# A change to a kernel

A Trainium2 kernel in raw Bass. Each change is traced through the code before it is run; then its result is given, and at the end why.

## The inputs

From the reference program:

~~~python
D_MODEL = 1024
BATCH = 1
SEQ = 256
DEPTH = 1
DEC_BATCH = 1
DEC_SEQ = 512
PAST_LEN = 128
GRID_W = 64
D_MIX = D_MODEL
D_ATTN = D_MIX // 2
D_CONV = D_MIX - D_ATTN
HEAD_DIM = 64
N_HEADS = D_ATTN // HEAD_DIM
NA_ROWS_MAX = 8
NA_COLS = 16
CONV_WIDTH = 31
N_GROUPS = 4
EXPERTS_PER_GROUP = 8
N_EXPERTS = N_GROUPS * EXPERTS_PER_GROUP
TOP_K = 2
D_EXPERT = D_MODEL // 2
MOE_BLOCK = 128
EPS = 1e-6
D_IN = 3 * D_ATTN + 2 * D_CONV
kernel_name = 'hymba_natten_conformer_hmoe_encoder'
_drawn_inputs = setup_inputs
def setup_inputs(seed: int = 0) -> dict:
    key = jax.random.key(seed)
    ks = jax.random.split(key, 24)
    f32 = jnp.float32
    nrm = lambda k, s, sc: jax.random.normal(k, s, f32) * sc
    return {
        'x_prompt': nrm(ks[0], (BATCH, SEQ, D_MODEL), 1.0),
        'x_sample': nrm(ks[1], (DEC_BATCH, DEC_SEQ, D_MODEL), 1.0),
        'norm1_g': 1.0 + nrm(ks[2], (DEPTH, D_MODEL), 0.02),
        'w_in': nrm(ks[3], (DEPTH, D_MODEL, D_IN), D_MODEL ** -0.5),
        'rpb': nrm(ks[4], (DEPTH, N_HEADS, 2 * NA_ROWS_MAX - 1, 2 * NA_COLS - 1), 0.1),
        'attn_out_g': 1.0 + nrm(ks[5], (DEPTH, D_ATTN), 0.02),
        'conv_w': nrm(ks[6], (DEPTH, CONV_WIDTH, D_CONV), CONV_WIDTH ** -0.5),
        'conv_b': nrm(ks[7], (DEPTH, D_CONV), 0.02),
        'conv_ln_g': 1.0 + nrm(ks[8], (DEPTH, D_CONV), 0.02),
        'conv_ln_b': nrm(ks[9], (DEPTH, D_CONV), 0.02),
        'conv_out_g': 1.0 + nrm(ks[10], (DEPTH, D_CONV), 0.02),
        'w_out': nrm(ks[11], (DEPTH, D_MIX, D_MODEL), D_MIX ** -0.5),
        'norm2_g': 1.0 + nrm(ks[12], (DEPTH, D_MODEL), 0.02),
        'w_group': nrm(ks[13], (DEPTH, D_MODEL, N_GROUPS), D_MODEL ** -0.5),
        'b_group': nrm(ks[14], (DEPTH, N_GROUPS), 0.01),
        'w_expert': nrm(ks[15], (DEPTH, N_GROUPS, D_MODEL, EXPERTS_PER_GROUP), D_MODEL ** -0.5),
        'b_expert': nrm(ks[16], (DEPTH, N_GROUPS, EXPERTS_PER_GROUP), 0.01),
        'w_e_gate': nrm(ks[17], (DEPTH, N_EXPERTS, D_MODEL, D_EXPERT), D_MODEL ** -0.5),
        'w_e_up': nrm(ks[18], (DEPTH, N_EXPERTS, D_MODEL, D_EXPERT), D_MODEL ** -0.5),
        'w_e_down': nrm(ks[19], (DEPTH, N_EXPERTS, D_EXPERT, D_MODEL), D_EXPERT ** -0.5),
        'final_g': 1.0 + nrm(ks[20], (D_MODEL,), 0.02),
    }
def setup_inputs(seed=0):
    import zlib
    import numpy as np
    out = dict(_drawn_inputs(seed))
    spreads = {}
    factors = {'conv_ln_g': 2.76,
     'conv_out_g': 2.671,
     'b_group': 15.766,
     'b_expert': 15.764,
     'final_g': 8.711,
     'attn_out_g': 4.898,
     'conv_ln_b': 5.516,
     'norm2_g': 3.916}
    for name, (base, spread) in spreads.items():
        noise = np.random.default_rng([zlib.crc32(name.encode()), seed]).standard_normal(out[name].shape)
        drawn = base * np.exp(spread * noise) if base else spread * noise
        out[name] = __import__('jax').numpy.asarray(drawn.astype(out[name].dtype))
    for name, factor in factors.items():
        out[name] = (out[name] * factor).astype(out[name].dtype)
    return out
~~~

## The kernel

This version passes the check below. Parts that the changes do not touch are left out, as marked.

~~~python
from contextlib import ExitStack
import numpy as np
import concourse.bass as bass
from concourse import mybir
ALU = mybir.AluOpType
ACT = mybir.ActivationFunctionType
F32 = mybir.dt.float32
F32R = mybir.dt.float32r
I32 = mybir.dt.int32
U32 = mybir.dt.uint32
AX = mybir.AxisListType
P = 128
D = 1024
KD = D // P
GRID = 64
LS, LP = 512, 256
T = LS + LP
NT = T // P
NTS = LS // P
SAMPLE, PROMPT = slice(0, LS), slice(LS, T)
RS, RP = LS // GRID, LP // GRID
H, DH = 8, 64
# ... lines 23 to 25 left out
HALO = TAPS // 2
# ... lines 27 to 40 left out
BLK = 32
QS = P // BLK
MAXB = 2 * T // BLK + E
NR = G + E
# ... lines 45 to 49 left out
NB = MAXB + 2
# ... lines 51 to 66 left out
NVEC = V_GO + KD
CHUNKS = [('conv', 0), ('conv', 1), ('v', 0), ('conv', 2), ('v', 1), ('conv', 3), ('qk', 0), ('qk', 1), ('qk', 2), ('qk', 3)]
RUNS = 2 * len(CHUNKS)
PAIRS = H // 2
# ... lines 71 to 77 stand in the diff
W_OUT_FROM, W_OUT_AT = (0, 1, 1, 0), (0, 2, 1, 0)
OUT = [(n, t) for n in range(OUT_CHUNKS - 2) for t in X_BACK]
OUT += [(n, t) for ts in ((0, 1), (2,), (3,), (4, 5)) for n in range(OUT_CHUNKS - 2, OUT_CHUNKS) for t in ts]
# ... lines 81 to 90 stand in the diff
        return 3 * DA + P * i + (0 if sub else D - DA)
# ... lines 92 to 100 left out
COST = dict(part=1.42, narrow=1.47, first=2.93, ht=1.05, sc=0.65, tn=0.45, va=0.6, inv=1.42, mean=0.95, meanb=1.9, var=1.45, rows=1.0, rowsb=0.6, ssc=1.45, asum=1.45,
# ... lines 102 to 117 left out
TURN_BANKS = ((4, 5), (0, 1), (4, 5), (0, 1), (4, 5), (0, 1))
# ... lines 119 to 125 left out
    work, before = {}, {}
    def add(name, after, cost=None):
        work[name] = (COST[name[0]] if cost is None else cost, {d for d in after if d is not None})
    def in_line(name, after, cost=None, line=None):
        key = line or name[0]
        add(name, list(after) + [before.get(key)], cost)
        before[key] = name
# ... lines 133 to 226 left out
        after = [("wlo", n)]
# ... lines 228 to 251 left out
    same = [r for r in range(run % 2, run, 2) if (r in EARLY_RUNS) == (run in EARLY_RUNS)]
# ... lines 253 to 261 left out
    for name, (_, after) in work.items():
# ... lines 263 to 266 left out
        engine, at = ENGINE[name[0]], 8.8 if name[0] == "strip" else 0.0
# ... lines 268 to 275 left out
        now, engine = min((max(free[e], min(waiting.values())), e) for e, waiting in ready.items() if waiting)
# ... lines 277 to 292 left out
    at, n = {}, 0
# ... lines 294 to 319 left out
def encoder(nc, x_prompt, x_sample, norm1, w_in, rpb, vectors, w_out, norm2, router_w, router_b,
            w_gate, w_up, w_down, final_g, y_prompt, y_sample):
    strips = nc.dram_tensor("strips", (H, STRIPS), F32, kind="Internal").ap()
    h_rows = nc.dram_tensor("h_rows", (QS * T, D // QS), F32, kind="Internal").ap()
    results = nc.dram_tensor("results", (2 * QS * T, D // QS), F32, kind="Internal").ap()
    h_whole, results_whole = (a.rearrange("(r s) d -> r (s d)", s=QS) for a in (h_rows, results))
# ... lines 326 to 331 left out
    with ExitStack() as ctx:
        def sb(name, shape, dt=F32):
            return ctx.enter_context(nc.sbuf_tensor(name, shape, dt))
        def sem(name):
            return ctx.enter_context(nc.semaphore(name))
# ... lines 337 to 365 left out
        with ExitStack() as middle:
            conv_hi = middle.enter_context(nc.sbuf_tensor("conv_hi", [P, JC, T], F32R))[:]
            middle.enter_context(nc.sbuf_tensor("between", [P, 2 * ZW + FW - JC * T], F32))
            conv_lo = middle.enter_context(nc.sbuf_tensor("conv_lo", [P, JC, T], F32R))[:]
# ... lines 370 to 394 left out
        taken_at = [(slot2_gu if t < 4 else slot2_dn)[:, 2 * (t % 4) * D:2 * (t % 4 + 1) * D].rearrange("p (j d) -> p j d", j=2)
# ... lines 396 to 398 left out
        QD = D // QS
        def next_of_block(n):
            nonlocal o
            o += n
            return big[:, o - n:o]
# ... lines 404 to 407 left out
        yb2 = [next_of_block(QD) for q in range(2)]
# ... lines 409 to 416 left out
        hots = sb("hots", [P, D])
        fin_g = hots[:]
        spare = sb("spare", [P, D])
        xr = spare[:, 0:QD].rearrange("p (k n) -> p k n", k=KD)
        parts_T = spare[:, 0:2 * P].rearrange("p (b n) -> p b n", b=2)
        both_halves = spare[:, 2 * P:2 * P + NR]
        once = sb("once", [P, NVEC + (KD + 1) * NR + KD + NT * NR])
        o = 0
        def next_of_once(n):
            nonlocal o
            o += n
            return once[:, o - n:o]
# ... lines 429 to 435 stand in the diff
        ones = sb("ones", [P, P])
# ... lines 437 to 445 left out
        ssf = sb("ssf", [P, NT]); rf = sb("rf", [P, NT])
# ... lines 447 to 464 left out
        before = hots[:, 0:SLOTS8 * E]
# ... lines 466 to 468 left out
        both = spare[:, D - SLOTS8 * E:D]
# ... lines 470 to 472 left out
        key, behind, at_place, from_place, row_of = (
            hots[0:n, 2 * NT * BLK + (NT + k) * E:2 * NT * BLK + (NT + k + 1) * E] for k, n in enumerate((P, E, E, E, E)))
        again = sb("again", [P, SLOTS8 * E]); silu_first = sb("silu_first", [P, 1]); sqrt_first = sb("sqrt_first", [P, 1])
        destf = sb("destf", [P, 2, NT])
        dest = sb("dest", [P, 2, NT], U32)
        lane = sb("lane", [P, P]); tile_at = sb("tile_at", [P, NT]); block_row = sb("block_row", [P, NB]); token = sb("token", [P, 2 * NT])
        lane_of = sb("lane_of", [P, 2, NT], U32)
        in_block = sb("in_block", [P, 2, NT]); block_at = sb("block_at", [P, 2, NT])
        row_hot = hots[:, 0:2 * NT * BLK].rearrange("p (a n) -> p a n", n=BLK)
# ... lines 482 to 487 stand in the diff
        next_hot = hots[:, 0:2 * NT * BLK].rearrange("p (e t n) -> p e t n", e=2, n=BLK)
        first_token, odd, odd_of = (t8[:].rearrange("p t e -> p (t e)")[:, 2 * NT * i:2 * NT * (i + 1)].rearrange("p (e t) -> p e t", e=2)
                                    for i in range(3))
        odd_of = odd_of.bitcast(U32)
        def summed(t):
            return ps[:, LATE_BANK[t]:LATE_BANK[t] + 2, :].rearrange("p a b -> p (a b)")
        def roots_by(t):
            return BY_POWER + 2 * (t + 1 - BY_POWER)
        late_hot = junk[:, 0:T].rearrange("p (t n) -> p t n", t=NT)
        row_tokens = sb("row_tokens", [P, NB]); late_token = sb("late_token", [P, 1]); late_over = sb("late_over", [P, 1])
        late_at = sb("late_at", [P, NT])
        o = (NT + 2) * D - 2 * NB
        nobody = next_of_block(NB)
        idx = next_of_block(NB).bitcast(U32)
        odd_quarter = sb("odd_quarter", [P, 1])
        late_scales = sb("late_scales", [P, 2, 2])
        o = AFTER_BLOCKS
        late_rows = next_of_block(2 * QD)
        root_of, root_block = rf[:], spare[:, QD + NB:QD + NB + NT * NB].rearrange("p (t n) -> p t n", n=NB)
        row_idx, second = nobody[:].bitcast(U32), spare[:, QD:QD + NB]
# ... lines 508 to 516 stand in the diff
        tile_in = [sem(f"tile_in{t}") for t in range(NT)]
# ... lines 518 to 529 left out
        bias_ready, zero_out, ssc_ready = sem("bias_ready"), sem("zero_out"), sem("ssc_ready")
# ... lines 531 to 552 left out
        h2_out, onehot_ready, idx_ps, idx_ready, idx_copied = (
            sem("h2_out"), sem("onehot_ready"), sem("idx_ps"), sem("idx_ready"), sem("idx_copied"))
# ... lines 555 to 558 left out
        xb_turned, xt_ready, y_done, y_evac = sem("xb_turned"), sem("xt_ready"), sem("y_done"), sem("y_evac")
        xb_in, y_out = ([sem(f"{what}{q}") for q in range(2)] for what in ("xb_in", "y_out"))
# ... lines 561 to 570 stand in the diff
        mean_ready = sem("mean_ready")
        sqf, rootf, fin_done, out_done = sem("sqf"), sem("rootf"), sem("fin_done"), sem("out_done")
        block = ctx.enter_context(nc.Block())
        def columns(g):
            return g // 2, (slice(LS, T) if g % 2 else slice(0, LS)), (LP if g % 2 else LS)
# ... lines 576 to 583 left out
        def logits(pe, t):
# ... lines 585 to 590 left out
            for k in range(KD):
                half = slice(64 * (k % 2), 64 * (k % 2) + NR)
# ... lines 593 to 598 left out
        def _(sp):
# ... lines 600 to 605 left out
            for t in range(NT):
                sp.dma_start(x[:, t, :], rows_of(x_prompt, x_sample, t)).then_inc(tile_in[t], 16)
# ... lines 608 to 747 left out
            sp.wait_ge(gates_ps, 1)
            sp.dma_start(fin_g, bass.AP(final_g.tensor, 0, [[0, P], [1, D]])).then_inc(norms_in, 16)
            sp.wait_ge(table_ready, 3)
            pairs = sp.value_load(table[0:1, 3 * E:3 * E + 1], min_val=(E - 7) // 2, max_val=MAXPAIRS)
# ... lines 752 to 760 stand in the diff
                sp.dma_start(rows_of(y_prompt, y_sample, t), taken_at[t][:, 0, :]).then_inc(out_done, 16)
            sp.wait_ge(out_done, 16 * NT)
        @block.gpsimd
        def _(pool):
            n_link = [0]
            def link(ins):
                n_link[0] += 1
                ins.then_inc(pch, 1)
                pool.wait_ge(pch, n_link[0])
# ... lines 770 to 784 left out
            nc.gpsimd.memset(again[:].rearrange("p (e t) -> p e t", t=SLOTS8)[:, :, 0:1], 0.0).then_inc(consts, 1)
# ... lines 786 to 811 left out
            for v, (R, nq, q0, k0, nk) in enumerate(VARIANTS):
                n = min(nk, 48 - k0)
                lo = mask[:, v, :].rearrange("p (r c) -> p r c", r=R)[:, :, 0:n]
                link(nc.gpsimd.affine_select(out=lo, in_=lo, compare_op=ALU.is_ge, fill=NEG,
                                             base=R * (k0 - q0 + 8) + R - 1, pattern=[[0, R], [R, n]],
# ... lines 817 to 819 left out
                nc.gpsimd.affine_select(out=hi, in_=hi, compare_op=ALU.is_ge, fill=NEG,
                                        base=R * (q0 - k0 + 7 - s), pattern=[[0, R], [-R, nk - s]],
# ... lines 822 to 828 stand in the diff
                    zero_rows(ZERO_AFTER[tuple(a[:2])], GROUP_AT[tuple(a[:2])])
# ... lines 830 to 847 left out
            def fetch(q):
                pool.indirect_dma_start(
                    out=xb2[q], out_offset=None, in_=h_rows,
                    in_offset=bass.IndirectOffsetOnAxis(ap=idx_of[q][:], axis=0),
                    bounds_check=QS * T - 1, oob_is_err=False).then_inc(xb_in[q], 16)
            def scales_column(b, q):
                nc.gpsimd.tensor_copy(scales_of[q][:].unsqueeze(2), row_scales[:, :, bass.ds(b, 1)]).then_inc(gate_copied, 1)
            def copy_targets(b, q):
                nc.gpsimd.tensor_copy(to_of[q][:], idx[:, bass.ds(b, 1)]).then_inc(to_copied, 1)
            def store_rows(b, q, copied=False):
                pool.wait_ge(y_evac, b + 2)
# ... lines 859 to 863 left out
                pool.indirect_dma_start(
                    out=results, out_offset=bass.IndirectOffsetOnAxis(ap=to_of[q][:], axis=0), in_=yb2[q], in_offset=None,
                    bounds_check=2 * QS * T - 1, oob_is_err=False).then_inc(y_out[q], 16)
            pool.wait_ge(zero_out, 16 * ZERO_TILES)
            pool.wait_ge(h2_out, 16 * NT)
            for q in range(2):
                pool.wait_ge(idx_ready, q + 1)
                fetch(q)
                pool.sem_inc(pool_passed, 1)
# ... lines 873 to 882 stand in the diff
            pairs = pool.value_load(table[0:1, 3 * E:3 * E + 1], min_val=(E - 7) // 2, max_val=MAXPAIRS)
            rest = pool.value_load(table[0:1, 3 * E + 1:3 * E + 2], min_val=2, max_val=3)
# ... lines 885 to 907 left out
            pool.wait_ge(tokens_out, 4)
            pool.wait_ge(xb_in[0], 16 * (pairs + rest) + 48)
            pool.sem_inc(pool_passed, 1)
            nc.gpsimd.tensor_copy(late_token[:], row_tokens[:, bass.ds(2 * pairs + rest + 4, 1)]).then_inc(late_copied, 1)
            pool.wait_ge(y_out[0], 16 * (pairs + rest + 1))
# ... lines 913 to 915 left out
            pool.wait_ge(gate_copied, 2 * pairs + rest + 5)
            pool.sem_inc(pool_passed, 1)
            pool.wait_ge(y_out[1], 16 * (pairs + 2))
            pool.wait_ge(y_out[0], 16 * (pairs + rest + 2))
            pool.sem_inc(pool_passed, 1)
            pool.wait_ge(late_copied, 1)
            for t in range(BY_POWER):
                pool.wait_ge(mean_ready, t + 1)
                nc.gpsimd.tensor_tensor(rf[:, t:t + 1], rf[:, t:t + 1], half_neg[:, 0:1], ALU.pow).then_inc(rootf, 1)
        @block.tensor
        def _(pe):
# ... lines 927 to 935 left out
            def stay_busy(products, bank=7):
                for _ in range(products):
                    pe.matmul(ps[:, bank, 0:P], ident[:], lane[:], start=True, stop=True)
# ... lines 939 to 975 left out
            def scores(k):
# ... lines 977 to 981 left out
                for e in range(2):
                    half = slice(e * DH, (e + 1) * DH)
# ... lines 984 to 1003 left out
            def values(k):
                j, t = divmod(k, NT)
                bank, cols = columns_of(t)
# ... lines 1007 to 1019 left out
            def inverse_sums(j):
# ... lines 1021 to 1023 left out
                for t in range(NT):
                    bank, cols = (4, slice(t * P, (t + 1) * P)) if t < 4 else (7, slice((t - 2) * P, (t - 1) * P))
# ... lines 1026 to 1060 left out
            def out(g, second):
# ... lines 1062 to 1079 left out
                for k in range(second * JC // 2, (second + 1) * JC // 2):
                    for m, (hi_w, hi_m) in enumerate(HI_LO):
                        own = mT_attn[:, t, hi_m, k, :] if part else (conv_hi, conv_lo)[hi_m][:, k, t * P:(t + 1) * P]
# ... lines 1083 to 1163 left out
            stay_busy(6)
            pe.wait_ge(order_ready, 3)
            pe.matmul(ps[0:E, 1, 0:1], behind, ones[0:E, 0:1], start=True, stop=True).then_inc(order_ps, 1)
            stay_busy(3)
# ... lines 1168 to 1170 left out
            stay_busy(4)
            pe.wait_ge(order_ready, 4)
            pe.matmul(ps[:, 3, 0:E], column[:, 1:2].to_broadcast([E, P]), from_place, start=True, stop=True).then_inc(order_ps, 1)
# ... lines 1174 to 1180 stand in the diff
                stay_busy(3, 2)
                for a in range(2 * NT):
                    if a == NT:
                        stay_busy(3, 2)
                    if a % NT == 0:
                        pe.wait_ge(onehot_ready, a // NT + 6)
                    mm = pe.matmul(ps[in_group(a), 3, 0:NB], row_hot[:, a, :], block_hot[:, a, :],
                                   start=(a < QS), stop=(a >= 2 * NT - QS))
                mm.then_inc(idx_ps, 1)
                pe.wait_ge(tokens_out, 1)
                pe.matmul(ps[:, 3, NB:2 * NB], over_groups, sums_of_groups[:, 0:NB], start=True, stop=True).then_inc(idx_ps, 1)
            def gates_of_rows():
# ... lines 1193 to 1207 stand in the diff
                    for a, (landed, target, w) in enumerate((gate, up)):
                        if k == 0:
                            pe.wait_ge(landed, target)
                        for c in range(2):
                            at = (2 * a + c) * BLK
# ... lines 1213 to 1218 stand in the diff
                        ((gate_in[s][1], head, gate_w[s][:, k1, :]), (up_in[s][1], target, up_w[s][:, k1, :]))]
# ... lines 1220 to 1223 left out
            def expert_block(s, target, halves, following, first=False):
# ... lines 1225 to 1228 left out
                if first:
                    pe.wait_ge(y_evac, b + 1)
# ... lines 1231 to 1236 stand in the diff
                pe.wait_ge(dn_in[s][1], target)
                pe.wait_ge(ht_ready, b + 1)
                for k in range(KF):
                    for c in range(QS):
                        mm = pe.matmul(ps[c * BLK:(c + 1) * BLK, 2, 0:QD], hbT[:, k, :], down_w[s][:, k, c * QD:(c + 1) * QD],
# ... lines 1242 to 1269 left out
            pe.wait_ge(late_y, 1)
# ... lines 1271 to 1277 stand in the diff
                    mm = pe.matmul(ps[:, LATE_BANK[t] + half, :], ident[:], taken_at[t][:, j, half * 512:(half + 1) * 512],
# ... lines 1279 to 1298 stand in the diff
                act.wait_ge(win_in[run % 2], 16 * (run // 2 + 1))
# ... lines 1300 to 1303 left out
                nc.scalar.activation(split_of(run)[:, run % 2, 0], w_raw[:, run % 2], ACT.Copy).then_inc(hi_done, 1)
            def hi_of_h(t):
                act.wait_ge(xps, t + 1)
                src = ps[:, 2 + 2 * (t % 3):4 + 2 * (t % 3), :].rearrange("p a (k n) -> p a k n", n=P)
                nc.scalar.activation(hT[:, :, 0, :, t * P:(t + 1) * P], src, ACT.Copy).then_inc(hhi_done, 1)
            def squares_of_x(t):
                act.wait_ge(tile_in[t], 16)
                if t >= 1:
                    act.wait_ge(sq1, t)
                nc.scalar.activation(junk, x[:, t, :], ACT.Square, accum_out=ss1[:, t:t + 1]).then_inc(sq1, 1)
# ... lines 1314 to 1364 left out
            def exponentials(k):
# ... lines 1366 to 1370 left out
                for e in range(2):
                    act.wait_ge(neg_done, 2 * k + e + 1)
                    nc.scalar.activation(by_row(prob[:, k % 2, e, :], t), in_rows(neg_s[:, e, :], t), ACT.Exp, scale=-1.0,
                                         bias=nmax[:, e:e + 1],
                                         accum_out=rsum[:, j % 2, e, t:t + 1]).then_inc(exp_done, 1)
# ... lines 1376 to 1425 left out
            def squares_of_x2(t):
# ... lines 1427 to 1429 left out
                nc.scalar.activation(junk if t < NT - 1 else h2[:, t, :], x[:, t, :], ACT.Square,
                                     accum_out=ss2[:, t:t + 1]).then_inc(sq2, 1)
            def turned_x2(t):
# ... lines 1433 to 1435 left out
                bank = TURN_BANKS[t][0]
# ... lines 1437 to 1439 left out
            def parts_out(t):
# ... lines 1441 to 1443 left out
                for half in (slice(0, NR), slice(64, 64 + NR)):
                    nc.scalar.activation(parts_T[half, t % 2, :], ps[half, PARTS_BANK[t], 0:P], ACT.Copy).then_inc(part_copied, 1)
# ... lines 1446 to 1482 left out
            nc.scalar.activation(silu_first[:], half_neg[:, 0:1], ACT.Silu).then_inc(y_evac, 1)
            def hidden(b):
                act.wait_ge(gu_done, b + 1)
# ... lines 1486 to 1517 stand in the diff
                else:
                    nc.scalar.activation(rf[:, t:t + 1], ssf[:, t:t + 1], ACT.Copy, scale=0.25 / D, bias=0.25 * EPS).then_inc(mean_ready, 1)
                    act.wait_ge(mean_ready, roots_by(t) - 1)
                    nc.scalar.activation(near_root[:, t:t + 1], rf[:, t:t + 1], ACT.Sqrt).then_inc(mean_ready, 1)
        @block.vector
        def _(dve):
            n_link = [0]
            def link(ins):
                n_link[0] += 1
                ins.then_inc(dch, 1)
                dve.wait_ge(dch, n_link[0])
# ... lines 1529 to 1538 left out
            def lo_of_h(t):
# ... lines 1540 to 1542 left out
                nc.vector.tensor_tensor(hT[:, :, 1, :, cols], src, fp32(hT[:, :, 0, :, cols]), ALU.subtract).then_inc(h_ready, 1)
            def lo_of_run(run):
                dve.wait_ge(hi_done, run + 1)
                hi, lo = split_of(run)[:, run % 2, 0], split_of(run)[:, run % 2, 1]
                nc.vector.tensor_tensor(lo, w_raw[:, run % 2], fp32(hi), ALU.subtract).then_inc(split_done, 1)
# ... lines 1548 to 1564 left out
            def glu(c, g):
# ... lines 1566 to 1571 left out
                first, R, n, cols = ((LS + HALO + 1) // 2, RP, LP, slice(LS, T)) if g % 2 else (0, RS, LS, slice(0, LS))
# ... lines 1573 to 1640 left out
            def shifted(k):
                j, t = divmod(k, NT)
                for e in range(2):
# ... lines 1644 to 1648 left out
                    nc.vector.tensor_tensor_reduce(out=neg_s[:, e, :], in0=ps[:, 2 + e, 0:256],
                                                   in1=bias[:, (2 * j + e) % 4, VARIANT_OF[t], :], scale=-1.0, scalar=3e38,
                                                   op0=ALU.add, op1=ALU.min,
                                                   accum_out=nmax[:, e:e + 1]).then_inc(neg_done, 1)
# ... lines 1653 to 1730 left out
            def in_group(ts):
                return ohg[:, ts].unsqueeze(3).to_broadcast([P, AHEAD, G, EG])
# ... lines 1733 to 1828 left out
            own = ident[0:E, 0:E]
# ... lines 1830 to 1850 left out
            V.tensor_tensor(next_hot[:, 0], lanes(lane[:, 2 * BLK - 1:BLK - 1:-1]), for_lanes(rank[:, 0, 0:NT]), ALU.is_equal).then_inc(onehot_ready, 1)
            V.tensor_tensor(next_hot[:, 1], lanes(lane[:, 2 * BLK - 1:BLK - 1:-1]), for_lanes(t1[:]), ALU.is_equal).then_inc(onehot_ready, 1)
# ... lines 1853 to 1869 left out
            def take_rows(b, q, landed):
                dve.wait_ge(xb_in[q], 16 * landed)
# ... lines 1872 to 1877 left out
            def rows_in(b):
                dve.wait_ge(xb_turned, b + 1)
                dve.wait_ge(gu_done, b)
                nc.vector.tensor_tensor(xT, xr, n2_T[:].unsqueeze(2).to_broadcast([P, KD, BLK]), ALU.mult).then_inc(xt_ready, 1)
            def hidden(b):
                for h in range(2):
                    fs = slice(h * P, (h + 1) * P)
# ... lines 1885 to 1888 left out
            def result(b, q, stored):
                dve.wait_ge(base_ready, b + 1)
                dve.wait_ge(y_done, b + 1)
# ... lines 1892 to 1897 stand in the diff
                nc.vector.tensor_scalar(base[q], rows, scales_of[q][:, 1:2], None, ALU.mult).then_inc(base_ready, 1)
# ... lines 1899 to 1907 left out
            link(V.tensor_tensor(table[0:1, 0:E], ends[0:1, 1:], ends[0:1, 0:E], ALU.subtract))
# ... lines 1909 to 1911 left out
            V.tensor_scalar(table[0:1, 3 * E + 2:4 * E + 2], ps[0:1, 3, E:2 * E], 1.0 / QS, -1.0, ALU.mult, ALU.add).then_inc(table_ready, 1)
            dve.wait_ge(order_ps, 5)
            startb = ps[:, 2, E:2 * E]
            link(V.scalar_tensor_tensor(pos, startb.unsqueeze(2).to_broadcast([P, E, NT]), float(BLK), rank_sb[:, :, 0:NT],
# ... lines 1916 to 1921 stand in the diff
            link(V.tensor_copy(dest[:], destf[:]))
# ... lines 1923 to 1926 left out
            link(V.tensor_tensor(block_at[:], destf[:], in_block[:], ALU.subtract))
            link(V.scalar_tensor_tensor(in_block[:], odd, (BLK - 1.0) / BLK, in_block[:], ALU.mult, ALU.subtract))
            link(V.scalar_tensor_tensor(in_block[:], in_block[:], -1.0, in_block[:], ALU.mult, ALU.max))
            def lanes_of(j):
                some = slice(j * NT, (j + 1) * NT)
# ... lines 1932 to 1952 left out
            V.scalar_tensor_tensor(gates_block, block_hot, 0.0, gates[:].rearrange("p j t -> p (j t)").unsqueeze(2).to_broadcast(
                [P, 2 * NT, NB]), ALU.is_gt, ALU.mult).then_inc(onehot_ready, 1)
            rows_in(1)
# ... lines 1956 to 1966 stand in the diff
            link(V.tensor_scalar(cnt2[:, 1:2], cnt2[:, 1:2], -5.0, None, ALU.add))
# ... lines 1968 to 1979 stand in the diff
            pairs = dve.value_load(table[0:1, 3 * E:3 * E + 1], min_val=(E - 7) // 2, max_val=MAXPAIRS)
            rest = dve.value_load(table[0:1, 3 * E + 1:3 * E + 2], min_val=2, max_val=3)
            def expert_block(b, q, stored, rows, next_q, landed):
# ... lines 1983 to 1988 stand in the diff
                for q in range(2):
# ... lines 1990 to 1995 left out
            with dve.Fori(1, rest) as j:
# ... lines 1997 to 2002 stand in the diff
                take_rows(b + 2, 0, pairs + j + 4)
                keep_rows(b + 2)
# ... lines 2005 to 2016 stand in the diff
            dve.wait_ge(late_copied, 1)
            link(V.tensor_scalar(late_over[:], late_token[:], float(QS * T), float(-QS * T), ALU.is_gt, ALU.mult))
            link(V.tensor_tensor(late_token[:], late_token[:], late_over[:], ALU.add))
            link(V.tensor_scalar(late_token[:], late_token[:], 1.0 / QS, None, ALU.mult))
            link(V.tensor_tensor(late_at[:], late_token[:].to_broadcast([P, NT]), tile_at[:], ALU.subtract))
# ... lines 2022 to 2047 stand in the diff
                    link(V.reciprocal(whole_root[:, t:t + 1], near_root[:, t:t + 1]))
                    link(V.scalar_tensor_tensor(whole_root[:, t:t + 1], whole_root[:, t:t + 1], rf[:, t:t + 1], near_root[:, t:t + 1],
# ... lines 2050 to 2061 stand in the diff
           w_out, norm2_g, w_group, b_group, w_expert, b_expert, w_e_gate, w_e_up, w_e_down, final_g):
    import concourse.bacc as bacc
    from concourse.bass_utils import run_bass_kernel_spmd
    def by_partition(a):
        return np.ascontiguousarray(np.asarray(a).reshape(-1, P).T)
# ... lines 2067 to 2090 left out
~~~

## The check

Each version is built for the chip and then run in the instruction-level simulator with its race detector on. The run must end, and the outputs must be finite and agree with the reference within bounds. A version can fail by a data race, a semaphore race, a deadlock, NaN or inf, wrong values, a read of memory that it has not written, or a refusal by the build. The simulator fills memory that was never written with NaN and refuses most reads of bytes that still belong to an earlier tile.

## Change 1, to the kernel above

~~~diff
--- before.py
+++ after.py
@@ -71,7 +71,10 @@
 ASLOTS = PAIRS * NT
 EARLY_RUNS = tuple(2 * CHUNKS.index(("v", i)) + sub for i in range(2) for sub in range(2))
 ON_SYNC = 4
-ZERO_FROM, ZERO_TILES = 4, 2 * NT
+ZERO_FROM = 4
+RESIDENT = 2
+ZEROED = [n for n in range(2 * NT) if n % NT >= RESIDENT]
+ZERO_TILES = len(ZEROED)
 OUT_COLS = 512
 OUT_CHUNKS = 2 * D // OUT_COLS
 X_BACK = (0, 1, 3, 4, 2, 5)
@@ -81,10 +84,8 @@
 HALF = NT * OUT_CHUNKS // 2
 OUT_BANK = [(0, 1, 5)[s % 3] if s < HALF else (7, 2)[s % 2] for s in range(len(OUT))]
 OUT_BEFORE = [max((b for b in range(s) if OUT_BANK[b] == OUT_BANK[s]), default=None) for s in range(len(OUT))]
-BY_PRODUCT = (0, 0, 1, 1, 1, 1)
-BY_HALVES = 1
 BY_POWER = 4
-LATE_BANK = (0, 6, 2, 4, 0, 6)
+LATE_BANK = (4, 6, 0, 2, 4, 6)
 def run_column(run):
     (kind, i), sub = CHUNKS[run // 2], run % 2
     if kind == "conv":
@@ -429,7 +430,7 @@
         vec = next_of_once(NVEC)
         wr = next_of_once(KD * NR).rearrange("p (k n) -> p k n", k=KD)
         br, n2_column, lg = next_of_once(NR), next_of_once(KD), next_of_once(NT * NR).rearrange("p (t n) -> p t n", t=NT)
-        base = [once[:, q * (QD + 2 * NB):q * (QD + 2 * NB) + QD] for q in range(2)]
+        base_even = once[:, 0:QD]
         n2_T = sb("n2_T", [P, KD])
         ident = sb("ident", [P, P])
         tri = sb("tri", [P, P])
@@ -482,6 +483,9 @@
         block_hot = junk[:, 0:2 * NT * NB].rearrange("p (a n) -> p a n", n=NB)
         o = AFTER_BLOCKS
         gates_block = next_of_block(2 * NT * NB).rearrange("p (a n) -> p a n", n=NB)
+        row_at = next_of_block(RESIDENT * P)
+        spread_rows = next_of_block(QD)
+        base = [base_even, next_of_block(QD)]
         over_groups, sums_of_groups = tri[:], hots[:, D - 3 * NB:]
         FIRST_ROW, NEXT_ROW = (1, 8), (2, 0)
         first_hot = junk[:, 0:NT * BLK].rearrange("p (t n) -> p t n", n=BLK)
@@ -508,9 +512,9 @@
         quarter_of = sb("quarter_of", [P, 1])
         idx_of = [sb(f"idx_of{q}", [P, 1], U32) for q in range(2)]
         to_of = [sb(f"to_of{q}", [P, 1], U32) for q in range(2)]
-        row_scales = once[:, QD:QD + 2 * NB].rearrange("p (i b) -> p i b", i=2)
+        row_scales = once[:, QD:QD + (2 + RESIDENT) * NB].rearrange("p (i b) -> p i b", i=2 + RESIDENT)
         key_first, rank_at = sb("key_first", [P, E])[:], row_tokens[:, 0:E]
-        scales_of = [sb(f"scales_of{q}", [P, 2]) for q in range(2)]
+        scales_of = [sb(f"scales_of{q}", [P, 2 + RESIDENT]) for q in range(2)]
         even = sb("even", [1, MAXPAIRS]); cnt2 = sb("cnt2", [1, 2])
         table = sb("table", [1, 4 * E + 3], I32)
         ps = ctx.enter_context(nc.psum_tensor("ps", [P, 8, 512], F32))
@@ -561,10 +565,11 @@
         to_copied, gates_ps, gate_copied = (
             sem("to_copied"), sem("gates_ps"), sem("gate_copied"))
         xb_kept = sem("xb_kept")
+        spread_in, hot_ready, spread_done = sem("spread_in"), sem("hot_ready"), sem("spread_done")
         gu_done, hb_ready, ht_ready = sem("gu_done"), sem("hb_ready"), sem("ht_ready")
         sg_ready = [sem(f"sg_ready{h}") for h in range(2)]
         pool_passed, gu_half = sem("pool_passed"), sem("gu_half")
-        xf_done, first_in = sem("xf_done"), [sem(f"first_in{t}") for t in range(1, NT)]
+        xf_done, first_in = sem("xf_done"), [sem(f"first_in{t}") for t in range(RESIDENT, NT)]
         base_ready = sem("base_ready")
         tokens_out, late_copied, late_ready, late_y, late_done = (
             sem("tokens_out"), sem("late_copied"), sem("late_ready"), sem("late_y"), sem("late_done"))
@@ -752,9 +757,9 @@
             rest = sp.value_load(table[0:1, 3 * E + 1:3 * E + 2], min_val=2, max_val=3)
             sp.wait_ge(y_out[1], 16 * (pairs + 2))
             sp.wait_ge(y_out[0], 16 * (pairs + rest + 2))
-            for t in range(NT):
+            for t in range(RESIDENT, NT):
                 for j in range(2):
-                    landed = first_in[t - 1] if t and j == 0 else tile_in[t]
+                    landed = tile_in[t] if j else first_in[t - RESIDENT]
                     sp.dma_start(taken_at[t][:, j, :], results_whole[j * T + t * P:j * T + (t + 1) * P, :]).then_inc(landed, 16)
             for t in range(NT):
                 sp.wait_ge(fin_done, t + 1)
@@ -822,7 +827,7 @@
                                         channel_multiplier=1).then_inc(consts, 1)
             def zero_rows(n, group):
                 pool.wait_ge(win_done, group + 1)
-                pool.dma_start(results_whole[P * n:P * (n + 1), :], spare[:]).then_inc(zero_out, 16)
+                pool.dma_start(results_whole[P * ZEROED[n]:P * (ZEROED[n] + 1), :], spare[:]).then_inc(zero_out, 16)
             pool.wait_ge(xs_ready, NT)
             for what, *a in ORDER:
                 if what == "win" and a[2] == parts_of(*a[:2]) - 1 and tuple(a[:2]) in ZERO_AFTER:
@@ -873,10 +878,10 @@
             pool.wait_ge(xb_kept, 1)
             pool.wait_ge(idx_ready, 3)
             fetch(0)
+            pool.wait_ge(idx_ready, 6)
             pool.wait_ge(tokens_out, 3)
             for q in range(2):
                 scales_column(q, q)
-            pool.wait_ge(idx_ready, 5)
             pool.wait_ge(base_ready, 2)
             load_rows(3, 1)
             pool.wait_ge(table_ready, 3)
@@ -1174,7 +1179,8 @@
             pe.wait_ge(order_ready, 5)
             pe.matmul(ps[:, 2, E:2 * E], column[:, 2:3].to_broadcast([E, P]), ident[0:E, 0:E], start=True, stop=True).then_inc(order_ps, 1)
             pe.matmul(ps[:, 3, E:2 * E], token[0:E, 0:1].to_broadcast([E, P]), at_place, start=True, stop=True).then_inc(order_ps, 1)
-            stay_busy(12)
+            for bank in range(LATE_BANK[0], LATE_BANK[0] + 2 * RESIDENT):
+                pe.matmul(ps[:, bank, :], again[:, 0:1].to_broadcast([P, P]), once[:, 0:512], start=True, stop=False)
             def in_group(a):
                 return slice(a % QS * BLK, (a % QS + 1) * BLK)
             def sums_of_rows():
@@ -1193,15 +1199,15 @@
                 stay_busy(2, 0)
                 pe.wait_ge(onehot_ready, 8)
                 for a in range(2 * NT):
-                    pe.matmul(ps[in_group(a), 5, 0:NB], row_hot[:, a, :], gates_block[:, a, :],
+                    pe.matmul(ps[in_group(a), 1, 0:NB], row_hot[:, a, :], gates_block[:, a, :],
                               start=(a < QS), stop=(a >= 2 * NT - QS))
                 for t in range(NT):
-                    mm = pe.matmul(ps[in_group(t), 5, NB:2 * NB], row_hot[:, t, :], root_block[:, t, :],
+                    mm = pe.matmul(ps[in_group(t), 1, NB:2 * NB], row_hot[:, t, :], root_block[:, t, :],
                                    start=(t < QS), stop=(t >= NT - QS))
                 mm.then_inc(idx_ps, 1)
                 stay_busy(2, 0)
                 pe.wait_ge(tokens_out, 2)
-                pe.matmul(ps[:, 5, 2 * NB:4 * NB], over_groups, sums_of_groups[:, NB:3 * NB], start=True, stop=True).then_inc(gates_ps, 1)
+                pe.matmul(ps[:, 1, 2 * NB:4 * NB], over_groups, sums_of_groups[:, NB:3 * NB], start=True, stop=True).then_inc(gates_ps, 1)
             def gate_up(gate, up, q):
                 for k in range(KD // 2):
                     flags = dict(start=(q == 0 and k == 0), stop=(q == 1 and k == KD // 2 - 1))
@@ -1213,6 +1219,15 @@
                             mm = pe.matmul(ps[at:at + BLK, 0, 0:2 * P], xT[:, q * KD // 2 + k, :],
                                            w[:, k, :].rearrange("p (h c f) -> p c h f", h=2, c=2)[:, c], **flags)
                 mm.then_inc(gu_done if q else gu_half, 1)
+            def spread(b):
+                pe.wait_ge(hot_ready, b + 1)
+                pe.wait_ge(spread_in, b + 1)
+                for first in range(2):
+                    for s in range(QS):
+                        t, own = (first + s) % 2, slice(s * BLK, (s + 1) * BLK)
+                        mm = pe.matmul(ps[:, LATE_BANK[t] + s // 2, s % 2 * QD:(s % 2 + 1) * QD], row_at[own, t * P:(t + 1) * P],
+                                       spread_rows[own, :], start=False, stop=False)
+                mm.then_inc(spread_done, 1)
             def in_slot(s, target, head):
                 k0, k1 = slice(0, KD // 2), slice(KD // 2, KD)
                 return [((gate_in[s][0], head, gate_w[s][:, k0, :]), (up_in[s][0], head, up_w[s][:, k0, :])),
@@ -1231,6 +1246,7 @@
                     sums_of_rows()
                     pe.wait_ge(table_ready, 2)
                 pe.reg_mov(count, pe.value_load(table[0:1, bass.ds(following, 1)], min_val=1, max_val=MAXN))
+                spread(b)
                 if not first:
                     pe.wait_ge(y_evac, b + 1)
                 pe.wait_ge(dn_in[s][0], target)
@@ -1271,7 +1287,7 @@
             def late(t, last):
                 for half in range(2):
                     own = slice(half * P // 2, (half + 1) * P // 2)
-                    mm = pe.matmul(ps[:, LATE_BANK[t] + half, :], late_hot[own, t, :], late_rows[own, :], start=True, stop=last)
+                    mm = pe.matmul(ps[:, LATE_BANK[t] + half, :], late_hot[own, t, :], late_rows[own, :], start=(t >= RESIDENT), stop=last)
                 return mm
             def added(t, j, last):
                 for half in range(2):
@@ -1279,20 +1295,18 @@
                                    start=False, stop=last)
                 return mm
             def stored(t):
-                pe.wait_ge(first_in[t - 1], 16)
+                pe.wait_ge(first_in[t - RESIDENT], 16)
                 added(t, 0, True).then_inc(late_done, 1)
             late(0, True).then_inc(late_done, 1)
             late(1, True).then_inc(late_done, 1)
             late(2, False)
             late(3, False)
             stored(2)
-            pe.wait_ge(xf_done, 1)
-            late(4, False)
             stored(3)
-            pe.wait_ge(xf_done, 2)
-            late(5, False)
-            stored(4)
-            stored(5)
+            for t in range(2):
+                pe.wait_ge(fin_done, t + 1)
+                late(4 + t, False)
+                stored(4 + t)
         @block.scalar
         def _(act):
             def hi_of_run(run):
@@ -1486,32 +1500,44 @@
                 for h in range(2):
                     fs = slice(h * P, (h + 1) * P)
                     nc.scalar.activation(sG[:, fs], ps[0:2 * BLK, 0, fs], ACT.Silu).then_inc(sg_ready[h], 1)
+            def rows_to_spread(b, q):
+                act.wait_ge(y_evac, b + 2)
+                nc.scalar.activation(spread_rows, yb2[q], ACT.Copy).then_inc(spread_in, 1)
             hidden(0)
             act.wait_ge(idx_ps, 3)
             nc.scalar.activation(sums_of_groups[:, 0:NB], ps[:, 3, 0:NB], ACT.Copy).then_inc(tokens_out, 1)
             act.wait_ge(idx_ps, 5)
-            nc.scalar.activation(sums_of_groups[:, NB:3 * NB], ps[:, 5, 0:2 * NB], ACT.Copy).then_inc(tokens_out, 1)
+            nc.scalar.activation(sums_of_groups[:, NB:3 * NB], ps[:, 1, 0:2 * NB], ACT.Copy).then_inc(tokens_out, 1)
             act.wait_ge(gates_ps, 1)
-            nc.scalar.activation(row_scales, ps[:, 5, 2 * NB:4 * NB].rearrange("p (i b) -> p i b", i=2), ACT.Copy).then_inc(tokens_out, 1)
+            nc.scalar.activation(row_scales[:, 0:2], ps[:, 1, 2 * NB:4 * NB].rearrange("p (i b) -> p i b", i=2), ACT.Copy).then_inc(tokens_out, 1)
             act.wait_ge(idx_ready, 5)
             nc.scalar.activation(row_tokens[:], ps[:, 3, NB:2 * NB], ACT.Copy).then_inc(tokens_out, 1)
+            rows_to_spread(0, 0)
             hidden(1)
+            rows_to_spread(1, 1)
             act.wait_ge(table_ready, 3)
             pairs = act.value_load(table[0:1, 3 * E:3 * E + 1], min_val=(E - 7) // 2, max_val=MAXPAIRS)
             rest = act.value_load(table[0:1, 3 * E + 1:3 * E + 2], min_val=2, max_val=3)
             with act.Fori(0, pairs) as i:
                 for q in range(2):
                     hidden(2 * i + (q + 2))
+                    rows_to_spread(2 * i + (q + 2), q)
             for q in range(2):
                 hidden(2 * pairs + (q + 2))
+                rows_to_spread(2 * pairs + (q + 2), q)
             with act.Fori(1, rest) as j:
                 hidden(2 * pairs + j + 3)
+                rows_to_spread(2 * pairs + j + 3, 0)
             hidden(2 * pairs + rest + 3)
+            rows_to_spread(2 * pairs + rest + 3, 0)
             hidden(2 * pairs + rest + 4)
             nc.scalar.activation(sqrt_first[:], quarter_of[:], ACT.Sqrt, scale=0.0)
             for t in range(NT):
-                act.wait_ge(xf_done, t + 1)
-                nc.scalar.activation(taken_at[t][:, 1, :], taken_at[t][:, 0, :], ACT.Square, accum_out=ssf[:, t:t + 1]).then_inc(sqf, 1)
+                if t < RESIDENT:
+                    act.wait_ge(late_done, t + 1)
+                else:
+                    act.wait_ge(xf_done, t + 1 - RESIDENT)
+                nc.scalar.activation(taken_at[t][:, 1, :], summed(t) if t < RESIDENT else taken_at[t][:, 0, :], ACT.Square, accum_out=ssf[:, t:t + 1]).then_inc(sqf, 1)
                 act.wait_ge(sqf, t + 1)
                 if t < BY_POWER:
                     nc.scalar.activation(rf[:, t:t + 1], ssf[:, t:t + 1], ACT.Copy, scale=1.0 / D, bias=EPS).then_inc(mean_ready, 1)
@@ -1892,6 +1918,10 @@
                 if stored is not None:
                     dve.wait_ge(y_out[q], 16 * stored)
                 nc.vector.scalar_tensor_tensor(yb2[q], ps[:, 2, 0:QD], scales_of[q][:, 0:1], base[q], ALU.mult, ALU.add).then_inc(y_evac, 1)
+            def hots(b, q):
+                dve.wait_ge(spread_done, b + 1)
+                nc.vector.tensor_tensor(row_at.rearrange("p (t n) -> p t n", t=RESIDENT), lane[:].unsqueeze(1).to_broadcast([P, RESIDENT, P]),
+                                        scales_of[q][:, 2:].unsqueeze(2).to_broadcast([P, RESIDENT, P]), ALU.is_equal).then_inc(hot_ready, 1)
             def residual(b, q, rows, free):
                 dve.wait_ge(gate_copied, b + 1)
                 dve.wait_ge(y_evac, free)
@@ -1916,6 +1946,8 @@
                                         ALU.mult, ALU.add))
             link(V.tensor_tensor(posd, sel, pos.rearrange("p e t -> p t e").unsqueeze(1).to_broadcast([P, 2, NT, E]), ALU.mult))
             link(V.tensor_reduce(destf[:], posd, AX.X, ALU.add))
+            V.memset(row_at, 0.0).then_inc(hot_ready, 1)
+            V.memset(spread_rows, 0.0).then_inc(spread_in, 1)
             take_rows(0, 0, 1)
             rows_in(0)
             keep_rows(None, yb2[1])
@@ -1956,11 +1988,16 @@
             dve.wait_ge(idx_ps, 4)
             link(V.tensor_scalar(nobody[:], ps[:, 3, NB:2 * NB], 0.0, float(4 * QS * T), ALU.is_equal, ALU.mult))
             link(V.tensor_scalar(second, ps[:, 3, NB:2 * NB], float(QS * T), float(-QS * T), ALU.is_gt, ALU.mult))
+            V.tensor_tensor(row_scales[:, 2], second, ps[:, 3, NB:2 * NB], ALU.add)
             link(V.tensor_tensor(second, second, nobody[:], ALU.add))
             V.scalar_tensor_tensor(idx_of[0][:], second[:, 2:3], quarter_of[:], ps[:, 3, NB + 2:NB + 3], ALU.add, ALU.add).then_inc(idx_ready, 1)
+            link(V.tensor_scalar(row_scales[:, 3], row_scales[:, 2], float(QS * P * RESIDENT), float(4 * QS * T), ALU.is_le, ALU.mult))
+            link(V.tensor_tensor(nobody[:], nobody[:], row_scales[:, 3], ALU.add))
             V.scalar_tensor_tensor(idx[:], nobody[:], quarter_of[:], ps[:, 3, NB:2 * NB], ALU.add, ALU.add).then_inc(idx_ready, 1)
             dve.wait_ge(idx_ready, 4)
             V.scalar_tensor_tensor(row_idx, second, quarter_of[:], ps[:, 3, NB:2 * NB], ALU.add, ALU.add).then_inc(idx_ready, 1)
+            link(V.tensor_scalar(row_scales[:, 2], row_scales[:, 2], 1.0 / QS, -1.0, ALU.mult, ALU.add))
+            V.tensor_scalar(row_scales[:, 3], row_scales[:, 2], float(-P), None, ALU.add).then_inc(idx_ready, 1)
             link(V.tensor_scalar(even[:], even[:], ends[0:1, E:], None, ALU.is_lt))
             link(V.tensor_reduce(cnt2[:, 0:1], even[:], AX.X, ALU.add))
             link(V.scalar_tensor_tensor(cnt2[:, 1:2], cnt2[:, 0:1], -2.0, ends[0:1, E:], ALU.mult, ALU.add))
@@ -1968,12 +2005,14 @@
             V.tensor_copy(table[0:1, 3 * E:3 * E + 2], cnt2[:]).then_inc(table_ready, 1)
             dve.wait_ge(xb_kept, 1)
             residual(0, 0, yb2[1], 1)
+            hots(0, 0)
             result(0, 0, None)
             residual(1, 1, xb2[1], 1)
             take_rows(2, 0, 2)
             hidden(1)
             rows_in(2)
             residual(2, 0, xb2[0], 2)
+            hots(1, 1)
             result(1, 1, None)
             take_rows(3, 1, 2)
             dve.wait_ge(table_ready, 3)
@@ -1983,6 +2022,7 @@
                 residual(b + 1, 1 - q, rows, b + 1)
                 hidden(b)
                 rows_in(b + 1)
+                hots(b, q)
                 result(b, q, stored)
                 take_rows(b + 2, next_q, landed)
             with dve.Fori(0, pairs) as i:
@@ -1997,6 +2037,7 @@
                 b = 2 * pairs + j + 3
                 hidden(b)
                 rows_in(b + 1)
+                hots(b, 0)
                 result(b, 0, pairs + j + 1)
                 dve.wait_ge(xb_kept, j + 2)
                 residual(b + 1, 0, xb2[1], b + 2)
@@ -2005,12 +2046,13 @@
             last = 2 * pairs + rest + 4
             hidden(last - 1)
             rows_in(last)
+            hots(last - 1, 0)
             result(last - 1, 0, pairs + rest + 1)
             link(V.tensor_scalar(odd_quarter[:], quarter_of[:], -3.0, None, ALU.is_equal))
             link(V.scalar_tensor_tensor(odd_quarter[:], quarter_of[:], -1.0, odd_quarter[:], ALU.is_equal, ALU.add))
             dve.wait_ge(gate_copied, last + 1)
-            link(V.tensor_scalar(late_scales[:, 1], scales_of[1][:], odd_quarter[:], None, ALU.mult))
-            link(V.tensor_tensor(late_scales[:, 0], scales_of[1][:], late_scales[:, 1], ALU.subtract))
+            link(V.tensor_scalar(late_scales[:, 1], scales_of[1][:, 0:2], odd_quarter[:], None, ALU.mult))
+            link(V.tensor_tensor(late_scales[:, 0], scales_of[1][:, 0:2], late_scales[:, 1], ALU.subtract))
             dve.wait_ge(xb_kept, rest + 2)
             V.tensor_scalar(late_rows[:, 0:QD], xb2[1], late_scales[:, 0, 1:2], None, ALU.mult)
             V.tensor_scalar(late_rows[:, QD:2 * QD], xb2[1], late_scales[:, 1, 1:2], None, ALU.mult).then_inc(base_ready, 1)
@@ -2022,26 +2064,15 @@
             V.tensor_tensor(late_hot, lane[:].unsqueeze(1).to_broadcast([P, NT, P]),
                             late_at[:].unsqueeze(2).to_broadcast([P, NT, P]), ALU.is_equal).then_inc(late_ready, 1)
             hidden(last)
-            def both_stored(t):
-                dve.wait_ge(tile_in[t], 64)
-                link(nc.vector.tensor_tensor(taken_at[t][:, 0, :], taken_at[t][:, 0, :], taken_at[t][:, 1, :], ALU.add))
             dve.wait_ge(base_ready, last + 1)
             dve.wait_ge(y_done, last + 1)
             V.scalar_tensor_tensor(late_rows[:, 0:QD], ps[:, 2, 0:QD], late_scales[:, 0, 0:1], late_rows[:, 0:QD], ALU.mult, ALU.add)
             V.scalar_tensor_tensor(late_rows[:, QD:2 * QD], ps[:, 2, 0:QD], late_scales[:, 1, 0:1], late_rows[:, QD:2 * QD],
                                    ALU.mult, ALU.add).then_inc(late_y, 1)
-            both_stored(0)
             def with_products(t):
                 dve.wait_ge(late_done, t + 1)
-                if t == BY_HALVES:
-                    dve.wait_ge(first_in[t - 1], 16)
-                    link(nc.vector.tensor_tensor(taken_at[t][:, 0, :], taken_at[t][:, 0, :], summed(t), ALU.add))
-                    dve.wait_ge(tile_in[t], 48)
-                    nc.vector.tensor_tensor(taken_at[t][:, 0, :], taken_at[t][:, 0, :], taken_at[t][:, 1, :], ALU.add).then_inc(xf_done, 1)
-                    return
-                if BY_PRODUCT[t]:
-                    dve.wait_ge(tile_in[t], 48)
-                nc.vector.tensor_tensor(taken_at[t][:, 0, :], taken_at[t][:, BY_PRODUCT[t], :], summed(t), ALU.add).then_inc(xf_done, 1)
+                dve.wait_ge(tile_in[t], 48)
+                nc.vector.tensor_tensor(taken_at[t][:, 0, :], taken_at[t][:, 1, :], summed(t), ALU.add).then_inc(xf_done, 1)
             def last_norm(t):
                 if t >= BY_POWER:
                     dve.wait_ge(mean_ready, roots_by(t))
@@ -2050,12 +2081,14 @@
                                                 ALU.mult, ALU.add))
                     V.reciprocal(rf[:, t:t + 1], whole_root[:, t:t + 1]).then_inc(rootf, 1)
                 dve.wait_ge(rootf, t + 1)
-                nc.vector.scalar_tensor_tensor(taken_at[t][:, 0, :], taken_at[t][:, 0, :], rf[:, t:t + 1], fin_g,
-                                               ALU.mult, ALU.mult).then_inc(fin_done, 1)
+                nc.vector.scalar_tensor_tensor(taken_at[t][:, 0, :], summed(t) if t < RESIDENT else taken_at[t][:, 0, :], rf[:, t:t + 1],
+                                               fin_g, ALU.mult, ALU.mult).then_inc(fin_done, 1)
             dve.wait_ge(norms_in, 16)
-            for t in range(NT):
+            for t in range(RESIDENT):
+                last_norm(t)
+            for t in range(RESIDENT, NT):
                 with_products(t)
-                if t:
+                if t > RESIDENT:
                     last_norm(t - 1)
             last_norm(NT - 1)
 def kernel(x_prompt, x_sample, norm1_g, w_in, rpb, attn_out_g, conv_w, conv_b, conv_ln_g, conv_ln_b, conv_out_g,
~~~

### Trace

1. Hunks in order.
- Constants: `RESIDENT = 2`; `ZEROED` drops results tiles 0, 1, 6, 7, so `ZERO_TILES` = 8. `LATE_BANK` becomes (4, 6, 0, 2, 4, 6).
- `base[1]` leaves `once`. `row_at`, `spread_rows` and `base[1]`, 256 columns each, go behind `gates_block`. `row_scales` and `scales_of` grow to four planes.
- New semaphores `spread_in`, `hot_ready`, `spread_done`; `first_in` shrinks to four.
- SP reloads tiles 2 to 5 only. Pool zeroes `ZEROED` tiles and waits `idx_ready` 6.
- PE primes banks 4 to 7, moves the gate sums from bank 5 to 1, adds `spread(b)`, and reorders the late products.
- ACT adds `rows_to_spread`; squares of tiles 0 and 1 read PSUM.
- DVE adds `hots`, two memsets and the row numbers; the last norm reads PSUM for tiles 0 and 1.

2. Do the row numbers pick the right token? PSUM holds 4*(token+1), plus 3072 for a second choice, and 0 for nobody. `second` is -3072 where the value exceeds 3072, so plane 2 is 4*(token+1) for either choice. `is_le` against 4*128*2 = 1024 covers tokens 0 to 255 and pushes their `idx` by 12288, past the bound 6143, so those stores are skipped. Plane 2 then becomes token, or -1 for nobody, and plane 3 token-128. Token 200 matches lane 72 only in tile 1; token 300 gives 300 and 172, no match; nobody gives -1 and -129, no match.

3. Is plane 2 ready when read? `V.tensor_tensor(row_scales[:, 2], ...)` has no increment. The next instruction is a `link` and another link precedes no read, so its reader follows a waited later instruction on the same FIFO engine. The last write increments `idx_ready` to 6: counts are 2 from the first fetch indices, then 3, 4, 5, 6. Pool waits 6 before `scales_column`, and `tokens_out` 3 covers planes 0 and 1. The ACT copy now writes `row_scales[:, 0:2]` only, disjoint from the DVE planes.

4. Space in `once`: NB = 48 + 32 + 2 = 82. `row_scales` spans 256 to 584, and the old `base[1]` reached 256+164+256 = 676, so it fits. The priming product reads `once[:, 0:512]`. Could a later write race with it? Planes 2 and 3 are written after `idx_ps` 4, ACT writes after `gates_ps`, and `base_even` after `gate_copied`; every one follows a later PE product, and MATMULs complete in program order.

5. Priming: `again[:, 0:1]` is a column that Pool's memset sets to 0.0, so zero times finite vectors gives zero. `start=True` on all 512 columns and 128 partitions clears and sets the bits; everything later uses `start=False`. Does anything restart banks 4 to 7? `stay_busy` defaults to bank 7, but the printed calls afterwards name bank 2 or 0, and the gate sums left bank 5. Hidden lines of `expert_block` cannot be checked. Hidden, hidden-down and order products print banks 0, 1, 2, 3.

6. Semaphores of the spread. The memsets give `hot_ready` 1 and `spread_in` 1; `spread(0)` waits 1 and 1 and adds zeros. DVE `hots(0,0)` waits `spread_done` 1, raises `hot_ready` to 2; `result(0)` raises `y_evac` to 2 (the silu warm-up gave 1). ACT waits 2, copies, `spread_in` 2. `spread(1)` waits 2 and 2. Middle trip b = 10: `spread(10)` waits 11 for block 9. Last: `spread(last)` adds block last-1, and block last goes through `late`. All blocks are counted once.

7. Reuse of buffers. `row_at` is rewritten by `hots(b)` after `spread_done` b+1. `spread_rows` is rewritten after `y_evac` b+2, which follows `hots(b)`, hence `spread(b)`. Can `result(b+1, 0)` overwrite `yb2[0]` while ACT copies block b, in the tail? `hots(b+1)` waits `spread(b+1)`, which waited `spread_in` b+2, the finished copy. That orders it.

8. Deadlock? ACT now stands at `rows_to_spread(b-1)` before `hidden(b)`. DVE issues `result(b-1)` before `hidden(b)`, and PE issues `spread(b-1)` before its down products. For b = 1, Pool's scales need `tokens_out` 3 and `idx_ready` 6, both raised ahead of any new wait of the engine that raises them. No cycle appears in printed lines.

9. Layout of `spread`: quarter s comes from partitions 32s to 32s+31 and lands in bank base + s//2, columns 256*(s%2). The order is banks 4, 6, 5, 7, 6, 4, 7, 5. The Trainium skill's PSUM page warns that two row tiles writing one bank × quadrant at once collide. Bank 6 is written by s=1 and, three products later, by s=0; these fp32 products are spaced by two products to other banks, with no wait. On one engine they are queue ordered; whether the race detector looks past that is not shown. This stays a residual risk.

10. New operands. `scales_column` copies [P,4,1] to [P,4,1]. `late_scales` slices 0:2. `hots` has a three-dimensional broadcast of lane and scales, in SBUF. ACT and DVE each read one PSUM input over two banks, as `summed` already allowed. Nobody rows in `yb2` multiply a zero one-hot; they must be finite, and stale `xb2` data is scaled by a zero scale exactly as `late_rows` needs.

11. Is `row_at` safe to memset so early? It lies in `big` behind `gates_block`, and the memset comes before `take_rows(0, 0, 1)`, whose `xb_in` wait implies `h2_out`. If the store to `h_rows` reads those columns, nothing printed on DVE waits for it. Which tensors overlay `big`, and the waits at lines 1830 to 1869, are left out. The same holds for whether `AFTER_BLOCKS` + 984 + 768 stays below 8028. Neither can be decided.

12. The name `hots` becomes local to the vector function. Printed DVE lines use only aliases built outside (`fin_g`, `next_hot`), so nothing printed meets it unbound.

13. The end. PE raises `late_done` to 1 and 2 with tiles 0 and 1, `stored(2)` and `stored(3)` to 3 and 4. ACT tile 0 waits `late_done` 1, writes `taken_at[0][:, 1, :]` after all PE weight reads; DVE `last_norm(0)` waits `rootf` 1, which follows the square. PE reuses banks 4, 5 after `fin_done` 1, with `start` true for t = 4. Tile 2: `xf_done` 1, ACT waits 3-2 = 1. `tile_in[2]` reaches 48 as before. Banks 0 to 3 for tiles 2 and 3 are free after `late_y`. `spare` zeros fill 8 tiles and SP reads exactly those 8.

14. Weighing: counts, numbering and reuse close. The riskiest new access is the early memset of `row_at`, with the row-tile writes of `spread` next; the spread's own hazards are closed by `dve.wait_ge(spread_done, b + 1)`. No printed line shows a fault, so a pass is expected, with a data race the likeliest alternative.

Verdict before the run: it passes the check (chance of passing: 66 in 100).

### Result

The version failed with a data race.

~~~text
PsumBankConflict: PSUM bank conflict (core 0): PE WRITE(ps) and the earlier PE WRITE(ps) both use PSUM bank 6, partitions 0-31, and nothing orders them: the earlier instruction is PE instruction #2032 and engine PE is only synchronized with PE instructions through #2029. PSUM collision: two Tensor Engine matmuls from different row tiles (stationary operands at SBUF partitions 32 and 0, tiling mode 32x128) write the same PSUM bank quadrant (partitions 0-127 and 0-127) without ordering. The PE array runs different row tiles of one tiling mode concurrently; on trn2 this is NRT error 1004 (PSUM_COLLISION) at 4 or more fp32 columns per matmul and silently wrong sums at 1-2 columns.
Prior Instruction I-3590 :  PE Matmult out=[dt.float32@ps_set+3328:[[4096, 128], [1, 256]]] in=[dt.float32@big_set+568792:[[17552, 32], [1, 256]], dt.float32@big_set+568664:[[17552, 32], [1, 128]]] start_tensor_calc=False stop_tensor_calc=False tile_size=(32, 128) tile_position=(32, 0) 
Current Instruction I-3593 :  PE Matmult out=[dt.float32@ps_set+3072:[[4096, 128], [1, 256]]] in=[dt.float32@big_set+7128:[[17552, 32], [1, 256]], dt.float32@big_set+7000:[[17552, 32], [1, 128]]] start_tensor_calc=False stop_tensor_calc=False tile_size=(32, 128) tile_position=(0, 0) 
~~~

## Trying a fix

Step 9 found it. ps_set+3328 is bank 6 from partition 32 (`s=1`, `first=0`, I-3590), ps_set+3072 the same bank from partition 0 (`s=0`, `first=1`, I-3593). Queue order is not enough: PE needs a completion wait between the passes, each of which uses four distinct banks.

~~~diff
--- before.py
+++ after.py
@@ -567,4 +567,5 @@
         xb_kept = sem("xb_kept")
         spread_in, hot_ready, spread_done = sem("spread_in"), sem("hot_ready"), sem("spread_done")
+        spread_half = sem("spread_half")
         gu_done, hb_ready, ht_ready = sem("gu_done"), sem("hb_ready"), sem("ht_ready")
         sg_ready = [sem(f"sg_ready{h}") for h in range(2)]
@@ -1228,4 +1229,7 @@
                         mm = pe.matmul(ps[:, LATE_BANK[t] + s // 2, s % 2 * QD:(s % 2 + 1) * QD], row_at[own, t * P:(t + 1) * P],
                                        spread_rows[own, :], start=False, stop=False)
+                    if first == 0:
+                        mm.then_inc(spread_half, 1)
+                        pe.wait_ge(spread_half, b + 1)
                 mm.then_inc(spread_done, 1)
             def in_slot(s, target, head):
~~~

The fourth product of the first pass completes after the other three, so the wait orders all four before a bank changes row tile. Between calls, `hots` waits `spread_done` and PE waits the following `hot_ready`. The count is b + 1, raised once per call, and the wait cannot block itself. One more semaphore must fit. Memory overlays in left-out lines, such as the early memset of `row_at`, may still hide a second fault. Chance of passing: 66 in 100.

The patched version passed the check.

The run confirms that the check accepts `spread` once PE waits for `spread_half` between the passes; the patched version was not run on a chip. It cures the fault and keeps the resident tiles. It gives up the overlap of the two passes, and waits for all four products where the fifth needs only the second. No other printed place needs the same mend: calls are already separated through `spread_done` and `hot_ready`.

## Why change 1 failed

The deciding rule is on the Trainium skill's PSUM page: different row tiles of one tiling mode must not write one bank × quadrant unsynchronised, even at disjoint columns. Before the change there was no `spread`, and `late` kept its two row tiles apart by `LATE_BANK[t] + half`. By that page a chip is exposed too: where two such writes overlap it raises error 1004 at four or more columns, and here there are 256. This kernel on a chip: not run.

The trace in hindsight. Step 9 had the place and the bank order, then leaned on "On one engine they are queue ordered" and took the two products between as spacing. Neither is a wait. The PSUM page that it cites asks for synchronisation between row tiles, so the general line that matmul writes land in issue order does not cover this case.

The printed `t, own = (first + s) % 2, slice(s * BLK, (s + 1) * BLK)` beside `LATE_BANK[t] + s // 2` shows two row tiles per bank, with only `mm.then_inc(spread_done, 1)` after all eight products.

Step 14 is false where it says that `dve.wait_ge(spread_done, b + 1)` closes the spread's own hazards: that wait orders one call against the next and nothing inside a call. Its sentence "No printed line shows a fault" is false for the same reason. Step 5 is too wide where it says that everything later uses `start=False`: `start=(t >= RESIDENT)` starts tiles 4 and 5 anew in banks 4 to 7. That does no harm, because each waits `fin_done` of the tile that held its banks. The space numbers of step 4 and the semaphore values of step 6 hold.

To carry over. When a change adds matmuls whose operands start at different 32-partition offsets, list the (row tile, bank) pair of each product between two waits that imply the earlier products are complete; two different row tiles of one tiling mode that write one bank quadrant there can collide, whichever columns they write, and queue order does not keep them apart.
